# A change to a kernel

A Trainium2 kernel in Tile. Each change is traced through the code before it is run; then its result is given, and at the end why.

## The inputs

From the reference program:

~~~python
D_MODEL = 4096
BATCH = 1
SEQ = 256
DEPTH = 1
GRID_W = 64
CTX_LEN = 256
HEAD_DIM = 128
D_ATT = D_MODEL // 2
N_Q_HEADS = D_ATT // HEAD_DIM
N_KV_HEADS = N_Q_HEADS // 4
Q_PER_KV = N_Q_HEADS // N_KV_HEADS
D_KV = N_KV_HEADS * HEAD_DIM
D_LRU = D_MODEL // 2
LRU_BLOCKS = 16
LRU_BLOCK_DIM = D_LRU // LRU_BLOCKS
CONV_WIDTH = 4
CONV_PAD = (2, 1)
LRU_C = 8.0
ROPE_THETA = 10000.0
Q_BLOCK = 128
D_MIX = D_ATT + D_LRU
D_IN = D_ATT + 2 * D_KV + D_ATT + D_LRU + D_LRU
SPLITS = (D_ATT, D_ATT + D_KV, D_ATT + 2 * D_KV, 2 * D_ATT + 2 * D_KV, 2 * D_ATT + 2 * D_KV + D_LRU)
EPS = 1e-6
kernel_name = "hymba_rglru_gqa_dit_layer"
_drawn_inputs = setup_inputs
def setup_inputs(seed: int = 0) -> dict:
    key = jax.random.key(seed)
    ks = jax.random.split(key, 20)
    f32 = jnp.float32
    nrm = lambda k, shape, s: jax.random.normal(k, shape, f32) * s
    a0 = jax.random.uniform(ks[16], (DEPTH, 2, D_LRU), f32, 0.9, 0.999)
    a_base = a0 ** (1.0 / LRU_C)
    lam = jnp.log(a_base) - jnp.log1p(-a_base)
    return {
        "x": nrm(ks[0], (BATCH, SEQ, D_MODEL), 1.0),
        "c": nrm(ks[1], (BATCH, D_MODEL), 1.0),
        "ctx": nrm(ks[2], (BATCH, CTX_LEN, D_MODEL), 1.0),
        "c_ctx": nrm(ks[3], (D_MODEL,), 1.0),
        "w_ada": nrm(ks[4], (DEPTH, D_MODEL, 3 * D_MODEL), D_MODEL ** -0.5),
        "b_ada": nrm(ks[5], (DEPTH, 3 * D_MODEL), 0.01),
        "norm_w": 1.0 + nrm(ks[6], (DEPTH, D_MODEL), 0.01),
        "w_in": nrm(ks[7], (DEPTH, D_MODEL, D_IN), D_MODEL ** -0.5),
        "q_norm_w": 1.0 + nrm(ks[8], (DEPTH, HEAD_DIM), 0.01),
        "k_norm_w": 1.0 + nrm(ks[9], (DEPTH, HEAD_DIM), 0.01),
        "conv_w": nrm(ks[10], (DEPTH, CONV_WIDTH, D_LRU), CONV_WIDTH ** -0.5),
        "conv_b": nrm(ks[11], (DEPTH, D_LRU), 0.01),
        "lru_wa": nrm(ks[12], (DEPTH, 2, LRU_BLOCKS, LRU_BLOCK_DIM, LRU_BLOCK_DIM), LRU_BLOCK_DIM ** -0.5),
        "lru_ba": nrm(ks[13], (DEPTH, 2, D_LRU), 0.01),
        "lru_wx": nrm(ks[14], (DEPTH, 2, LRU_BLOCKS, LRU_BLOCK_DIM, LRU_BLOCK_DIM), LRU_BLOCK_DIM ** -0.5),
        "lru_bx": nrm(ks[15], (DEPTH, 2, D_LRU), 0.01),
        "lru_lambda": lam,
        "out_norm_att": 1.0 + nrm(ks[17], (DEPTH, D_ATT), 0.01),
        "out_norm_lru": 1.0 + nrm(ks[18], (DEPTH, D_LRU), 0.01),
        "w_out": nrm(ks[19], (DEPTH, D_MIX, D_MODEL), D_MIX ** -0.5),
    }
def setup_inputs(seed=0):
    import zlib
    import numpy as np
    out = dict(_drawn_inputs(seed))
    spreads = {}
    factors = {'b_ada': 4.221,
     'norm_w': 8.0,
     'q_norm_w': 8.0,
     'k_norm_w': 8.0,
     'conv_b': 8.0,
     'lru_ba': 64.0,
     'lru_bx': 64.0,
     'out_norm_att': 63.911,
     'out_norm_lru': 63.83}
    for name, (base, spread) in spreads.items():
        noise = np.random.default_rng([zlib.crc32(name.encode()), seed]).standard_normal(out[name].shape)
        drawn = base * np.exp(spread * noise) if base else spread * noise
        out[name] = __import__('jax').numpy.asarray(drawn.astype(out[name].dtype))
    for name, factor in factors.items():
        out[name] = (out[name] * factor).astype(out[name].dtype)
    return out
~~~

## The kernel

This version passes the check below. Parts that the changes do not touch are left out, as marked.

~~~python
import math
from contextlib import ExitStack
import concourse.bass as bass
import concourse.tile as tile
from concourse import mybir
from concourse._compat import with_exitstack
F32 = mybir.dt.float32
F32R = mybir.dt.float32r
AF = mybir.ActivationFunctionType
ALU = mybir.AluOpType
AX = mybir.AxisListType
D = 4096
SEQ = 256
CTX = 256
NT = SEQ + CTX
KT = D // 128
G = 4
NG = KT // G
HD = 128
NKV = 4
QPK = 4
NH = 16
D_ATT = 2048
D_KV = 512
D_LRU = 2048
NB = 16
EPS = 1e-6
C_Q, C_K, C_V, C_GA, C_XL, C_GL = 0, 2048, 2560, 3072, 5120, 7168
RAW = 6
MOD_V = 0
GATE_EVENTS = (28, 4, 4, 4, 4, 2, 2, 2, 2, 4, 4, 2, 0, 11, 11, 11, 11, 11, 11, 11, 5)
NCONST = 128 + 2 + 4 * 128
@with_exitstack
def kernel_body(
    ctx: ExitStack,
    tc: tile.TileContext,
    x: bass.AP,
    c: bass.AP,
    cx: bass.AP,
    c_ctx: bass.AP,
    w_ada: bass.AP,
    b_ada: bass.AP,
    norm_w: bass.AP,
# ... lines 44 to 54 left out
    out_norm_lru: bass.AP,
    w_out: bass.AP,
    consts: bass.AP,
    out: bass.AP,
):
    nc = tc.nc
    V, S, T = nc.vector, nc.scalar, nc.tensor
    cp = ctx.enter_context(tc.tile_pool(name="cp", bufs=1))
    h4 = ctx.enter_context(tc.tile_pool(name="h4", bufs=22))
    a8 = ctx.enter_context(tc.tile_pool(name="a8", bufs=6))
    rawp = ctx.enter_context(tc.tile_pool(name="rawp", bufs=RAW))
    hlp = ctx.enter_context(tc.tile_pool(name="hlp", bufs=6))
    lrp = ctx.enter_context(tc.tile_pool(name="lrp", bufs=4))
    t2p = ctx.enter_context(tc.tile_pool(name="t2p", bufs=4))
    gap = ctx.enter_context(tc.tile_pool(name="gap", bufs=1))
    smp = ctx.enter_context(tc.tile_pool(name="smp", bufs=2))
    drp = ctx.enter_context(tc.tile_pool(name="drp", bufs=1, space=bass.MemoryType.DRAM))
    psp = ctx.enter_context(tc.tile_pool(name="psp", bufs=8, space=bass.MemoryType.PSUM))
    ctx.enter_context(tc.manual_schedule())
    def h4t(shape, dt=F32):
        return h4.tile(shape, dt, tag="h4", name="h4t")
    def a8t(shape, dt=F32):
        return a8.tile(shape, dt, tag="a8", name="a8t")
    def t2t(shape, dt=F32):
        return t2p.tile(shape, dt, tag="t2", name="t2t")
    def lrt(shape, dt=F32):
        return lrp.tile(shape, dt, tag="lr", name="lrt")
    def bank():
        return psp.tile([128, 512], F32, tag="ps", name="ps")
    events = []
    def ev(fn, *loads):
        return (fn, loads)
    def play():
        loads = [l for _, ls in events for l in ls]
        tiles, nxt = [], 0
        for fn, ls in events:
            while nxt < len(loads) and len(tiles) < RAW:
                shape, src = loads[nxt]
                raw = rawp.tile(shape, F32, tag="raw", name="raw")
                nc.sync.dma_start(raw, src)
                tiles.append(raw)
                nxt += 1
            mine, tiles = tiles[: len(ls)], tiles[len(ls) :]
            fn(*mine)
    def skew(items, stages):
        out_ = []
        for t in range(len(items) + len(stages) - 1):
            def step(t=t):
                for s in reversed(range(len(stages))):
                    if 0 <= t - s < len(items):
                        stages[s](items[t - s])
            out_.append(ev(step))
        return out_
    def spread(steps, sides):
        total = sum(len(p) for _, p in steps)
        done = [0] * len(sides)
        at = 0
        for pre, pieces in steps:
            events.extend(pre)
            for p in pieces:
                events.append(p)
                at += 1
                for i, (lst, a, b) in enumerate(sides):
                    want = int(len(lst) * min(max((at / total - a) / (b - a), 0.0), 1.0) + 1e-6)
                    events.extend(lst[done[i] : want])
                    done[i] = max(want, done[i])
        for i, (lst, a, b) in enumerate(sides):
            events.extend(lst[done[i] :])
    con = cp.tile([128, 130], F32, name="con")
    ident = con[:, 0:128]
    sel = con[:, 128:130]
    epsc = cp.tile([128, 1], F32, name="epsc")
    ones_c = cp.tile([128, 1], F32, name="ones_c")
    par_t = lrt([128, 512])
    par = par_t[:, 0:384].rearrange("p (i n) -> p i n", i=3)
    cin = par_t[:, 384 : 384 + 2 * KT].rearrange("p (v k) -> p v k", v=2)
    nc.sync.dma_start(cin[:, 0, :], c[0].rearrange("(p k) -> p k", p=128))
    nc.sync.dma_start(cin[:, 1, :], c_ctx.rearrange("(p k) -> p k", p=128))
    sc32 = [lrt([128, KT // 2, 32]) for _ in range(2)]
    sc = cp.tile([128, 2, KT], F32, name="sc")
    tnh = smp.tile([128, 2, KT], F32, tag="cs", bufs=1, name="tnh")
    for i in range(2):
        V.memset(sc32[i], 0.0)
    V.memset(epsc, EPS)
    V.memset(ones_c, 1.0)
    V.memset(par, 0.0)
    S.activation(tnh, cin, AF.Tanh, scale=0.5)
    V.scalar_tensor_tensor(out=tnh, in0=tnh, scalar=1.0, in1=cin, op0=ALU.add, op1=ALU.mult)
    V.tensor_scalar_mul(sc, tnh, 0.5)
    for i in range(2):
        for v in range(2):
            V.tensor_copy(sc32[i][:, :, v], sc[:, v, KT // 2 * i : KT // 2 * i + KT // 2])
    root = cp.tile([128, 1], F32, name="root")
    S.activation(root, epsc, AF.Sqrt)
    parT = cp.tile([128, 3, 128], F32, name="parT")
# ... lines 150 to 155 left out
    lp = cp.tile([128, 2, 32], F32, name="lp")
    rope = cp.tile([128, 2, 2, 128], F32, name="rope")
    gT = cp.tile([128, KT], F32, name="gT")
    st = cp.tile([128, 4, NG], F32, name="st")
    rs = cp.tile([128, 4], F32, name="rs")
    xg, cg = [], []
    def load_stream(dst, src):
        for g in range(NG):
            a = h4t([128, 2, 512])
            nc.sync.dma_start(a, src[0, :, 512 * g : 512 * g + 512].rearrange("(t p) d -> p t d", p=128))
            dst.append(a)
    def load_first_params():
        nc.sync.dma_start(con, consts[:, 0:130])
        nc.sync.dma_start(par[0:96, 0, :], b_ada[0].rearrange("(j p) -> j p", p=128))
        nc.sync.dma_start(par[96:128, 0, :], norm_w[0].rearrange("(j p) -> j p", p=128))
    def load_params():
        nc.sync.dma_start(par[0:16, 1, :], out_norm_att[0].rearrange("(j p) -> j p", p=128))
        nc.sync.dma_start(par[16:32, 1, :], out_norm_lru[0].rearrange("(j p) -> j p", p=128))
        nc.sync.dma_start(par[32:48, 1, :], conv_b[0].rearrange("(j p) -> j p", p=128))
        nc.sync.dma_start(par[48:112, 1, :], conv_w[0].rearrange("k (j p) -> (k j) p", p=128))
        nc.sync.dma_start(par[112:113, 1, :], k_norm_w)
        nc.sync.dma_start(par[0:32, 2, :], lru_ba[0].rearrange("d (j p) -> (d j) p", p=128))
        nc.sync.dma_start(par[32:64, 2, :], lru_bx[0].rearrange("d (j p) -> (d j) p", p=128))
        nc.sync.dma_start(par[64:96, 2, :], lru_lambda[0].rearrange("d (j p) -> (d j) p", p=128))
    def row_stat(s, tiles, g):
        for t in range(2):
            j = t2t([128, 512])
            S.activation(j, tiles[g][:, t], AF.Square, accum_out=st[:, 2 * s + t, g : g + 1])
    def row_rstd(s):
        r = rs[:, 2 * s : 2 * s + 2]
        V.reduce_sum(out=r, in_=st[:, 2 * s : 2 * s + 2], axis=AX.X)
        S.activation(r, r, AF.Sqrt, bias=epsc, scale=1.0 / D)
        V.reciprocal(out=r, in_=r)
    def params(*rows):
        pp = bank()
        for i in rows:
            T.transpose(pp[:, 128 * i : 128 * i + 128], par[:, i, :], ident)
        V.tensor_copy(parT[:, rows[0] : rows[-1] + 1], pp[:, 128 * rows[0] : 128 * rows[-1] + 128].rearrange("p (i n) -> p i n", n=128))
        if rows[0] == 0:
            V.tensor_scalar_add(b_sc, b_sc, 1.0)
        else:
            V.tensor_scalar_mul(parT[:, 2, 0:64], parT[:, 2, 0:64], 0.5)
            V.tensor_scalar_mul(parT[:, 1, 0:32], parT[:, 1, 0:32], 0.5)
    def decay():
        tl = smp.tile([128, 4, 32], F32, tag="cs", bufs=1, name="tl")
# ... lines 201 to 206 left out
        V.tensor_tensor(out=tl[:, 2], in0=tl[:, 1], in1=tl[:, 1], op=ALU.mult)
        V.memset(tl[:, 3], 1.0 / 17.0)
        for k in (15, 13, 11, 9, 7, 5, 3, 1):
            V.tensor_tensor(out=tl[:, 3], in0=tl[:, 3], in1=tl[:, 2], op=ALU.mult)
            V.tensor_scalar_add(tl[:, 3], tl[:, 3], 1.0 / k)
        V.tensor_tensor(out=tl[:, 3], in0=tl[:, 3], in1=tl[:, 1], op=ALU.mult)
        V.tensor_scalar(out=tl[:, 0], in0=tl[:, 0], scalar1=0.0, scalar2=4.0, op0=ALU.max, op1=ALU.mult)
        V.scalar_tensor_tensor(out=lp[:, 0], in0=tl[:, 3], scalar=8.0, in1=tl[:, 0], op0=ALU.mult, op1=ALU.add)
        V.tensor_scalar_mul(lp[:, 1], lp[:, 0], -1.0)
    def rope_events(w):
        tabs = []
        def load():
            tab = lrt([128, 2, 2, 128])
            nc.sync.dma_start(tab.rearrange("p t f d -> p (t f d)"), consts[:, 130:642])
            tabs.append(tab)
            for t in range(2):
                nc.sync.dma_start(rope[:, t, 0], w.to_broadcast([128, 128]))
                rv = rope[:, t, 1].rearrange("p (a h f) -> p a h f", a=2, h=2)
                wv = w.rearrange("o (a h f) -> o a h f", a=2, h=2)
                for a in range(2):
                    for h in range(2):
                        nc.sync.dma_start(rv[:, a, h], wv[:, a, 1 - h].to_broadcast([128, 32]))
        def mul():
            V.tensor_tensor(out=rope, in0=rope, in1=tabs[0], op=ALU.mult)
        return [ev(load), ev(mul)]
    def mod_events(k0, nk, out_):
        n = 128 * nk
        step = 1024 // n
        quads = KT // 4
        evs = []
        for part, col0 in enumerate((128 * k0, D + 128 * k0)):
            on_v = MOD_V if part == 1 and nk == G else 0
            v_quads = [(quads * (2 * i + 1)) // (2 * on_v) for i in range(on_v)]
            p_quads = [q for q in range(quads) if q not in v_quads]
            src = w_ada[0, :, col0 : col0 + n].rearrange("(p k) n -> p k n", p=128)
            d = {}
            def on_vector(w, k, first, d=d, step=step, n=n):
                if first:
                    d["acc"] = [lrt([128, n]) for _ in range(2)]
                for v in range(2):
                    a = d["acc"][v]
                    for i in range(step):
                        s_ = sc[:, v, k + i : k + i + 1]
                        if first and i == 0:
                            V.tensor_scalar_mul(a, w[:, i], s_)
                        else:
                            V.scalar_tensor_tensor(out=a, in0=w[:, i], scalar=s_, in1=a, op0=ALU.mult, op1=ALU.add)
            def on_tensor(*ws, k, d=d, step=step, n=n, p_quads=p_quads):
                if k == 4 * p_quads[0]:
                    d["ps"] = bank()[:, 0:n]
                for i in range(step * len(ws)):
                    quad, q = divmod(k + i, 4)
                    T.matmul(
                        d["ps"][32 * q : 32 * q + 32, :],
                        sc32[(k + i) // (KT // 2)][:, (k + i) % (KT // 2)],
                        ws[i // step][:, i % step],
                        start=quad == p_quads[0],
# ... lines 264 to 266 left out
            k = 0
            while k < KT:
                quad = k // 4
                if quad in v_quads:
                    for kk in range(k, k + 4, step):
                        evs.append(ev(lambda w, kk=kk, f=on_vector, first=kk == 4 * v_quads[0]: f(w, kk, first),
                                      ([128, step, n], src[:, kk : kk + step])))
                    k += 4
                else:
                    m = max(4, step)
                    evs.append(ev(lambda *ws, k=k, f=on_tensor: f(*ws, k=k),
                                  *(([128, step, n], src[:, kk : kk + step]) for kk in range(k, k + m, step))))
                    k += m
            def row(d=d, n=n):
                r = t2t([128, n])
                S.copy(r, d["ps"])
                out_.append((r, d.get("acc")))
            if part == 0:
                evs.append(row)
            else:
                evs.append(row)
        return [e if isinstance(e, tuple) else ev(e) for e in evs]
    hx, hc = [None] * NG, [None] * NG
    abs_ = {}
    def coeff_events(k0, nk, rows):
        d = {}
        def sums():
            po = d["po"] = bank()
            for i, (row, acc) in enumerate(rows):
                for j in range(nk):
                    o, b = 8 * i + 2 * j, slice(128 * j, 128 * j + 128)
                    T.matmul(po[:, o : o + 2], row[:, b], sel, start=True, stop=acc is None, skip_group_check=True)
                    if acc is not None:
                        for v in range(2):
                            T.matmul(po[:, o + v : o + v + 1], acc[v][:, b], ones_c, start=False, stop=v == 1, skip_group_check=True)
        def fin():
            pv = d["po"][:, 0:16].rearrange("p (i j v) -> p i j v", i=2, v=2)[:, :, 0:nk]
            ab = smp.tile([128, 2, G, 2], F32, tag="ab", name="ab")[:, :, 0:nk]
            js = slice(k0, k0 + nk)
            V.tensor_tensor(out=ab[:, 0], in0=pv[:, 0], in1=b_sh[:, js].unsqueeze(2).to_broadcast([128, nk, 2]), op=ALU.add)
            V.tensor_tensor(out=ab[:, 1], in0=pv[:, 1], in1=b_sc[:, js].unsqueeze(2).to_broadcast([128, nk, 2]), op=ALU.add)
            V.tensor_tensor(out=ab[:, 1], in0=ab[:, 1], in1=nw[:, js].unsqueeze(2).to_broadcast([128, nk, 2]), op=ALU.mult)
            abs_[k0] = ab
        return [ev(sums), ev(fin)]
    def scale_rows(k0, nk, ss=(0, 1)):
        g, b = k0 // G, slice(128 * (k0 % G), 128 * (k0 % G + nk))
        for s in ss:
            xs = (xg, cg)[s][g]
            for t in range(2):
                S.activation(xs[:, t, b], xs[:, t, b], AF.Copy, scale=rs[:, 2 * s + t : 2 * s + t + 1])
    def prep_events(k0, nk, ss=(0, 1)):
        d = {}
        def turn(i):
            g, k = divmod(k0 + i, G)
            for s in ss:
                hh_ = (hx, hc)[s]
                if hh_[g] is None:
                    hh_[g] = [h4t([128, G, 256], F32R) for _ in range(2)]
            pt = d["pt", i] = bank()
            for s in ss:
                for t in range(2):
                    j = 2 * s + t
                    T.transpose(pt[:, 128 * j : 128 * j + 128], (xg, cg)[s][g][:, t, 128 * k : 128 * k + 128], ident)
        def modulate(i):
            g, k = divmod(k0 + i, G)
            ht = d["ht", i] = t2t([128, 2, 256])
            pt = d["pt", i]
            for s in ss:
                f = dict(scale=abs_[k0][:, 1, i, s : s + 1], bias=abs_[k0][:, 0, i, s : s + 1])
                S.activation(ht[:, s], pt[:, 256 * s : 256 * s + 256], AF.Identity, **f)
                S.activation((hx, hc)[s][g][0][:, k], pt[:, 256 * s : 256 * s + 256], AF.Identity, **f)
        def rest(i):
            g, k = divmod(k0 + i, G)
            for s in ss:
                hh = (hx, hc)[s][g]
                V.tensor_tensor(out=hh[1][:, k], in0=d["ht", i][:, s], in1=hh[0][:, k].bitcast(F32), op=ALU.subtract)
        return [ev(lambda: scale_rows(k0, nk, ss))] + skew(list(range(nk)), [turn, modulate, rest])
    units = []
    def unit(w_l, k0, kw, c0, cw):
        units.append(dict(load=([128, kw, cw], w_l[128 * k0 : 128 * (k0 + kw), c0 : c0 + cw].rearrange("(k p) n -> p k n", p=128))))
        return len(units) - 1
    def conv(u):
        if u >= len(units):
            return []
        shape, _ = units[u]["load"]
        def split(raw):
            hi = hlp.tile(shape, F32R, tag="hl", name="whi")
            lo = hlp.tile(shape, F32R, tag="hl", name="wlo")
            S.copy(hi, raw)
            V.tensor_tensor(out=lo, in0=raw, in1=hi.bitcast(F32), op=ALU.subtract)
            units[u]["hl"] = (hi, lo)
        return [ev(split, units[u]["load"])]
    def W(u, k, c, n):
        return tuple(p[:, k, c : c + n] for p in units[u]["hl"])
    accs = {}
    def acc_tile(name):
        if name not in accs:
            accs[name] = a8t([128, 4, 512])
        return accs[name]
    def accum(a, ps, k0):
        if k0 == 0:
            V.tensor_copy(a, ps)
        else:
            V.tensor_tensor(out=a, in0=ps, in1=a, op=ALU.add)
    pending = []
    def flush():
        for f in pending:
            f()
        pending.clear()
    def piece(mms, done=None):
        def go():
            mms()
            flush()
            if done is not None:
                pending.append(done)
        return ev(go)
    def kv_pieces(u, k0, nk, cw, c0, s, parts):
        hh_ = (hx, hc)[s]
        out_ = []
# ... lines 386 to 401 left out
            def done(d=d, name=name, cb=cb):
                accum(acc_tile(name)[:, 2 * s : 2 * s + 2, cb : cb + 256], d["ps"].rearrange("p (t n) -> p t n", t=2), k0)
# ... lines 404 to 406 left out
                def both(mms=mms):
                    mms(0)
                    mms(1)
# ... lines 410 to 412 left out
        out_ = []
        for pr in pairs:
            d = {}
            def mms(i0, i1, d=d, pr=pr):
                if i0 == 0:
                    d["ps"] = bank()
                for i in range(i0, i1):
                    g, k = divmod(k0 + i, G)
                    for z in range(3):
                        for j, (cc, b, s) in enumerate(pr):
                            hi, lo = (p[:, k] for p in (hx, hc)[s][g])
                            wh, wl = W(u, i, cc, 128)
                            a, b_ = ((wh, hi), (wh, lo), (wl, hi))[z]
                            f, e = i == 0 and z == 0 and j == 0, i == nk - 1 and z == 2 and j == 1
                            T.matmul(d["ps"][:, 256 * j : 256 * j + 256], a, b_, start=f, stop=e, skip_group_check=True)
            def done(d=d, pr=pr):
                b, s = pr[0][1:]
                a = acc_tile(f"l{b // 4}")
                if pr[0][2] != pr[1][2]:
                    accum(a[:, b % 4], d["ps"], k0)
                else:
                    accum(a[:, b % 4 : b % 4 + 2, 256 * s : 256 * s + 256], d["ps"].rearrange("p (b t) -> p b t", b=2), k0)
# ... lines 435 to 441 left out
    for k0, nk in groups:
# ... lines 443 to 446 left out
        )
    def group_steps(gi, ss):
        k0, nk = groups[gi]
        cw = 1024 // nk
# ... lines 451 to 465 left out
    def with_conv(steps, ahead=2):
        return [(conv(u + ahead), pieces) for u, pieces in steps]
# ... lines 468 to 471 left out
    def first_loads():
        load_first_params()
        load_stream(xg, x)
    events.append(ev(load_first_params))
    events.extend(first[:2])
    events.append(ev(lambda: load_stream(xg, x)))
    events.extend(first[2:5])
    events.append(ev(lambda: (load_stream(cg, cx), load_params())))
    events.extend(first[5:])
    events.append(ev(lambda: params(0)))
    events.extend(rows_ev)
    events.extend(coeff_events(*groups[0], rows0))
    for g in range(NG):
        events.append(ev(lambda g=g: row_stat(0, xg, g)))
    events.append(ev(lambda: row_rstd(0)))
    events.extend(prep_events(*groups[0], (0,)))
    for u in range(3):
        events.extend(conv(u))
    spread([([], p) for _, p in group_steps(0, (0,))], [([ev(lambda g=g: row_stat(1, cg, g)) for g in range(NG)], 0.0, 1.0)])
    events.append(ev(flush))
    events.append(ev(lambda: row_rstd(1)))
    events.extend(prep_events(*groups[0], (1,)))
    gate_q = []
    for gi, gr in enumerate(groups):
        sides = []
        if gi + 1 < len(groups):
            nxt = groups[gi + 1]
            rows = []
# ... lines 500 to 502 left out
        if gi == 1:
            sides.append(([ev(lambda: (params(1, 2), decay()))] + rope_events(k_norm_w), 0.2, 1.0))
        if gi == len(groups) - 1:
            sides.append((gate_q, 0.0, 1.0))
        if gi == 0:
            st0 = group_steps(0, (1,))
            spread([([], st0[0][1]), (conv(3), st0[1][1]), (conv(4), st0[2][1])], sides)
        elif gi == len(groups) - 1:
            last_group = (group_steps(gi, (0, 1)), sides)
        else:
            spread(with_conv(group_steps(gi, (0, 1))), sides)
    def gate_events(j):
        d = {}
        src = w_ada[0, :, 2 * D + 512 * j : 2 * D + 512 * j + 512].rearrange("(p k) n -> p k n", p=128)
        def mul(w, k):
            if k == 0:
                d["acc"] = gap.tile([128, 512], F32, tag="ga", name="gacc")
            for i in range(2):
                s_ = sc[:, 0, k + i : k + i + 1]
                if k + i == 0:
                    V.tensor_scalar_mul(d["acc"], w[:, i], s_)
                else:
                    V.scalar_tensor_tensor(out=d["acc"], in0=w[:, i], scalar=s_, in1=d["acc"], op0=ALU.mult, op1=ALU.add)
        def sums():
            d["pg"] = bank()
            for i in range(4):
                T.matmul(d["pg"][:, i : i + 1], d["acc"][:, 128 * i : 128 * i + 128], ones_c, start=True, stop=True)
        def fin():
            V.tensor_tensor(out=gT[:, 4 * j : 4 * j + 4], in0=d["pg"][:, 0:4], in1=b_ga[:, 4 * j : 4 * j + 4], op=ALU.add)
        return [ev(lambda w, k=k: mul(w, k), ([128, 2, 512], src[:, k : k + 2])) for k in range(0, KT, 2)] + [ev(sums), ev(fin)]
    gate_all = [e for j in range(8) for e in gate_events(j)]
    gate_at = [0]
    def gate_some(i):
        a = gate_at[0]
        gate_at[0] = a + GATE_EVENTS[i]
        return gate_all[a : gate_at[0]]
    gate_q.extend(gate_some(0))
    q_units = [[[unit(w_in[0], G * g + 2 * h, 2, C_Q + 512 * j, 512) for h in range(2)] for g in range(NG)] for j in range(4)]
    def gate_units(c0):
        return [[[unit(w_in[0], G * g, G, c0 + 512 * j + 256 * h, 256) for h in range(2)] for g in range(NG)] for j in range(4)]
    ga_units, gl_units = gate_units(C_GA), gate_units(C_GL)
    o_units = [[[unit(w_out[0], G * g + 2 * h, 2, 512 * j, 512) for h in range(2)] for g in range(NG)] for j in range(8)]
    spread(with_conv(last_group[0]), last_group[1])
    xl_d = drp.tile([4, 128, 4, 512], F32, name="xl_d")
    def spill():
        for i in range(4):
            nc.sync.dma_start(xl_d[i], accs[f"l{i}"])
            accs[f"l{i}"] = None
    def rows_steps(us, left, done):
        ps = []
        steps = []
        for g in range(NG):
            for h in range(2):
                u = us[g][h]
                def mms(t, u=u, g=g, h=h):
                    if g == 0 and h == 0:
                        ps.append(bank())
                    tk = slice(128 * t, 128 * t + 128)
                    for i in range(2):
                        hi, lo = (p[:, 2 * h + i, tk] for p in left[g])
                        wh, wl = W(u, i, 0, 512)
                        f, e = g == 0 and h == 0 and i == 0, g == NG - 1 and h == 1 and i == 1
                        T.matmul(ps[t], hi, wh, start=f, stop=False)
                        T.matmul(ps[t], hi, wl, start=False, stop=False)
                        T.matmul(ps[t], lo, wh, start=False, stop=e)
                end = g == NG - 1 and h == 1
                steps.append([u, [
                    piece(lambda mms=mms: mms(0), (lambda: done(0, ps)) if end else None),
                    piece(lambda mms=mms: mms(1), (lambda: done(1, ps)) if end else None),
                ]])
        return steps
    def cols_steps(us, done):
        ps = []
        steps = []
        for g in range(NG):
            for h in range(2):
                u = us[g][h]
                def mms(m, u=u, g=g, h=h):
                    if g == 0 and m == 0:
                        ps.append(bank())
                    o = ps[h][:, 256 * m : 256 * m + 256]
                    for k in range(G):
                        hi, lo = (p[:, k] for p in hx[g])
                        wh, wl = W(u, k, 128 * m, 128)
                        f, e = g == 0 and k == 0 and m == 0, g == NG - 1 and k == G - 1 and m == 1
                        T.matmul(o, wh, hi, start=f, stop=False, skip_group_check=True)
                        T.matmul(o, wh, lo, start=False, stop=False, skip_group_check=True)
                        T.matmul(o, wl, hi, start=False, stop=e, skip_group_check=True)
                end = g == NG - 1
                steps.append([u, [
                    piece(lambda mms=mms: mms(0)),
                    piece(lambda mms=mms: mms(1), (lambda h=h: done(h, ps[h])) if end else None),
                ]])
        return steps
    def norm_cols(ss):
        S.activation(ss, ss, AF.Sqrt, bias=epsc, scale=1.0 / HD)
        V.reciprocal(out=ss, in_=ss)
    def sum_squares(src, ss):
        for n in range(4):
            j = t2t([128, 128])
            S.activation(j, src[:, n], AF.Square, accum_out=ss[:, n : n + 1])
    def scale_heads(src, ss, dst):
        V.tensor_tensor(out=dst, in0=src, in1=ss.unsqueeze(2).to_broadcast([128, 4, 128]), op=ALU.mult)
    def rotate(a, t):
        o = t2t([128, 4, 128])
        av = a.rearrange("p n (a h f) -> p n a h f", a=2, h=2)
        ov = o.rearrange("p n (a h f) -> p n a h f", a=2, h=2)
        sv = rope[:, t, 1].rearrange("p (a h f) -> p a h f", a=2, h=2)
        for ax in range(2):
            for h in range(2):
                V.tensor_tensor(
                    out=ov[:, :, ax, h], in0=av[:, :, ax, 1 - h],
                    in1=sv[:, ax, h].unsqueeze(1).to_broadcast([128, 4, 32]), op=ALU.mult,
                )
        V.tensor_tensor(out=a, in0=a, in1=rope[:, t, 0].unsqueeze(1).to_broadcast([128, 4, 128]), op=ALU.mult)
        V.tensor_tensor(out=a, in0=a, in1=o, op=ALU.add)
    res = {}
    def key_events():
        d = {}
        def kv(t):
            return accs["k"][:, t].rearrange("p (n d) -> p n d", n=4)
        def start():
            d["ss"] = smp.tile([128, 4, 4], F32, tag="ss", name="ss")
            for t in range(4):
                sum_squares(kv(t), d["ss"][:, t])
        def norm():
            norm_cols(d["ss"])
        def mul(t):
            scale_heads(kv(t), d["ss"][:, t], kv(t))
            if t < 2:
                rotate(kv(t), t)
        def turn(t):
            d["pt", t] = bank()
            for n in range(4):
                T.transpose(d["pt", t][:, 128 * n : 128 * n + 128], kv(t)[:, n], ident)
        def put(t):
            if t == 0:
                res["kT"] = a8t([128, 4, 512])
            dst = res["kT"][:, :, 128 * t : 128 * t + 128]
            src = d["pt", t].rearrange("p (n k) -> p n k", n=4)
            if t < 2:
                S.copy(dst, src)
            else:
                S.activation(dst, src, AF.Copy, scale=kwc)
        return [ev(start), ev(norm)] + skew([0, 1, 2, 3], [mul, turn, put])
    att = [None, None]
    scale = HD ** -0.5
    def q_head_events(j, ps):
        d = {}
        def pv(t):
            return ps[t].rearrange("p (n d) -> p n d", n=4)
        def start():
            d["ss"] = smp.tile([128, 4, 4], F32, tag="ss", name="ss")
            for t in range(2):
                sum_squares(pv(t), d["ss"][:, t])
        def norm():
            norm_cols(d["ss"][:, 0:2])
        def mul():
            d["aa"] = [t2t([128, 4, 128]) for _ in range(2)]
            for t in range(2):
                scale_heads(pv(t), d["ss"][:, t], d["aa"][t])
        def turn(t):
            d["pt", t] = bank()
            for n in range(4):
                T.transpose(d["pt", t][:, 128 * n : 128 * n + 128], d["aa"][t][:, n], ident)
        def put(t):
            if t == 0:
                res["qT"] = h4t([128, 4, 256])
            S.copy(res["qT"][:, :, 128 * t : 128 * t + 128], d["pt", t].rearrange("p (n k) -> p n k", n=4))
        return [ev(start), ev(norm), ev(mul)] + skew([0, 1], [lambda t: rotate(d["aa"][t], t), turn, put])
    def attend_events(kv):
        d = {}
        def scores(it):
            b, h = it
            if it == (0, 0) and kv % 2 == 0:
                att[kv // 2] = a8t([128, 8, 256])
            d["sc", it] = bank()
            T.matmul(d["sc", it], res["qT"][:, h, 128 * b : 128 * b + 128], res["kT"][:, kv], start=True, stop=True)
        def softmax(it):
            mx = d["mx", it] = smp.tile([128, 2], F32, tag="mx", bufs=3, name="mx")
            V.reduce_max(out=mx[:, 0:1], in_=d["sc", it], axis=AX.X)
            V.tensor_scalar_mul(mx[:, 0:1], mx[:, 0:1], -scale)
            p = d["p", it] = t2t([128, 512])
            S.activation(p, d["sc", it], AF.Exp, bias=mx[:, 0:1], scale=scale, accum_out=mx[:, 1:2])
        def weigh(it):
            mx = d["mx", it]
            V.reciprocal(out=mx[:, 1:2], in_=mx[:, 1:2])
            V.tensor_scalar_mul(d["p", it], d["p", it], mx[:, 1:2])
        def turn(it):
            pt = d["pt", it] = bank()
            for k in range(4):
                T.transpose(pt[:, 128 * k : 128 * k + 128], d["p", it][:, 128 * k : 128 * k + 128], ident)
        def put(it):
            b, h = it
            if h % 2 == 0:
                d["pT", b, h // 2] = h4t([128, 4, 2, 128])
            S.copy(d["pT", b, h // 2][:, :, h % 2], d["pt", it].rearrange("p (k q) -> p k q", k=4))
        def values(it):
            b, h = it
            if h % 2 == 0:
                return
            i = h // 2
            if i == 0:
                d["po", b] = bank()
            for k in range(4):
                T.matmul(
                    d["po", b][:, 256 * i : 256 * i + 256], accs["v"][:, k, 128 * kv : 128 * kv + 128],
                    d["pT", b, i][:, k].rearrange("p h q -> p (h q)"), start=i == 0 and k == 0, stop=i == 1 and k == 3,
                    skip_group_check=True,
                )
        def keep(it):
            b, h = it
            if h != 3:
                return
            po = d["po", b].rearrange("p (h q) -> p h q", h=4)
            S.copy(att[kv // 2][:, 4 * (kv % 2) : 4 * (kv % 2) + 4, 128 * b : 128 * b + 128], po)
            sm = post[:, 1024 + 512 * b : 1024 + 512 * b + 512]
            if kv == 0:
                S.activation(sm, d["po", b], AF.Square)
            else:
                d["sq", b] = t2t([128, 512])
                S.activation(d["sq", b], d["po", b], AF.Square)
        def gather(it):
            b, h = it
            if h == 3 and kv > 0:
                sm = post[:, 1024 + 512 * b : 1024 + 512 * b + 512]
                V.tensor_tensor(out=sm, in0=sm, in1=d["sq", b], op=ALU.add)
        return skew([(b, h) for b in range(2) for h in range(4)], [scores, softmax, weigh, turn, put, values, keep, gather])
    def rstd_att_events():
        d = {}
        def sums():
            d["ps"] = bank()
            for b in range(2):
                for h in range(4):
                    T.matmul(
                        d["ps"][:, 128 * b : 128 * b + 128], ones, post[:, 1024 + 512 * b + 128 * h : 1024 + 512 * b + 128 * h + 128],
                        start=b == 0 and h == 0, stop=b == 1 and h == 3, skip_group_check=True,
                    )
        return [ev(sums), ev(lambda: rstd(d["ps"][:, 0:256], D_ATT, r_att))]
    def rstd(ps, n, r):
        S.activation(r, ps, AF.Sqrt, bias=epsc, scale=1.0 / n)
        V.reciprocal(out=r, in_=r)
    lru = [None, None]
    lw = {}
    def lru_load(n):
        if n >= NB:
            return
        wg = lrt([128, 2, 2, 128])
        for z, wz in enumerate((lru_wa, lru_wx)):
            nc.sync.dma_start(wg[:, :, z], wz[0, :, n].rearrange("d i j -> i d j"))
        xin = lrt([128, 2, 256])
        nc.sync.dma_start(xin, xl_d[n // 4, :, n % 4].rearrange("p (s t) -> p s t", s=2))
        lw[n] = wg, xin
    def lru_events(n):
        d = {}
        nn = slice(n, n + 1)
        def conv1():
            if n % 8 == 0:
                lru[n // 8] = a8t([128, 8, 256])
            wg, xin = lw[n]
            u = d["u"] = lrt([128, 2, 256])
            S.activation(u, xin, AF.Identity, scale=cvw[2][:, nn], bias=cvb[:, nn])
            for k, (a, b) in ((1, (slice(1, 256), slice(0, 255))), (0, (slice(2, 256), slice(0, 254))), (3, (slice(0, 255), slice(1, 256)))):
                V.scalar_tensor_tensor(out=u[:, :, a], in0=xin[:, :, b], scalar=cvw[k][:, nn], in1=u[:, :, a], op0=ALU.mult, op1=ALU.add)
        def uf():
            return d["u"].rearrange("p s t -> p (s t)")
        def gate(r, z):
            d["g", z] = bank()
            T.matmul(d["g", z], lw[n][0][:, r, z], uf(), start=True, stop=True)
        def q(r):
            return slice(16 * r + n, 16 * r + n + 1)
        def tha(r):
            S.activation(d["TH"][:, r], d["g", 0], AF.Tanh, scale=0.5, bias=hba[:, q(r)])
        def thx(r):
            S.activation(d["TI"][:, r], d["g", 1], AF.Tanh, scale=0.5, bias=hbx[:, q(r)])
            S.activation(d["A"][:, r], d["TH"][:, r], AF.Exp, scale=lp[:, 1, q(r)], bias=lp[:, 1, q(r)])
            S.activation(d["TH"][:, r], d["TH"][:, r], AF.Tanh, scale=lp[:, 0, q(r)], bias=lp[:, 0, q(r)])
        def square(r):
            d["sq"] = t2t([128, 512])
            S.activation(d["sq"], d["A"][:, r], AF.Square)
        def gain(r):
            V.scalar_tensor_tensor(out=d["TH"][:, r], in0=d["sq"], scalar=1.0, in1=d["TH"][:, r], op0=ALU.add, op1=ALU.mult)
        def s2():
            gate(0, 0)
        def s3():
            d["A"], d["TH"], d["TI"] = (h4t([128, 2, 512]) for _ in range(3))
            tha(0)
            gate(0, 1)
        def s4():
            thx(0)
            gate(1, 0)
        def s5():
            lru_load(n + 1)
            square(0)
            tha(1)
            gate(1, 1)
        def s6():
            gain(0)
            thx(1)
            square(1)
        def s7():
            gain(1)
            V.scalar_tensor_tensor(
                out=d["TI"], in0=d["TI"], scalar=1.0, in1=uf().unsqueeze(1).to_broadcast([128, 2, 512]), op0=ALU.add, op1=ALU.mult
            )
        def s8():
            S.activation(d["TH"], d["TH"], AF.Sqrt, scale=0.25)
        def s9():
            V.tensor_tensor(out=d["TI"], in0=d["TI"], in1=d["TH"], op=ALU.mult)
        def s10():
            A, B, H = d["A"], d["TI"], d["TH"]
            for r in range(2):
                cs, xs = ((slice(256, 512), slice(0, 256)), (slice(511, 255, -1), slice(255, None, -1)))[r]
                last = slice(511, 512) if r == 0 else slice(256, 257)
                V.tensor_tensor_scan(out=H[:, r, cs], data0=A[:, r, cs], data1=B[:, r, cs], initial=0.0, op0=ALU.mult, op1=ALU.add)
                V.tensor_tensor_scan(out=H[:, r, xs], data0=A[:, r, xs], data1=B[:, r, xs], initial=H[:, r, last], op0=ALU.mult, op1=ALU.add)
        def s11():
            o = lru[n // 8][:, n % 8]
            V.tensor_tensor(out=o, in0=d["TH"][:, 0, 0:256], in1=d["TH"][:, 1, 0:256], op=ALU.add)
            if n == 0:
                S.activation(sm_l, o, AF.Square)
            else:
                d["sq"] = t2t([128, 256])
                S.activation(d["sq"], o, AF.Square)
        def s12():
            if n:
                V.tensor_tensor(out=sm_l, in0=sm_l, in1=d["sq"], op=ALU.add)
        return [ev(f) for f in (conv1, s2, s3, s4, s5, s6, s7, s8, s9, s10, s11, s12)]
    def rstd_lru_events():
        d = {}
        def sums():
            d["ps"] = bank()
            T.matmul(d["ps"][:, 0:256], ones, sm_l, start=True, stop=True)
        return [ev(sums), ev(lambda: rstd(d["ps"][:, 0:256], D_LRU, r_lru))]
    def gate_done(j, dst, onw):
        def done(h, ps):
            for m in range(2):
                o = ps[:, 256 * m : 256 * m + 256]
                sg = t2t([128, 256])
                n = 4 * j + 2 * h + m
                S.activation(sg, o, AF.Tanh, scale=0.5)
                V.scalar_tensor_tensor(out=sg, in0=sg, scalar=1.0, in1=o, op0=ALU.add, op1=ALU.mult)
                a = dst[n // 8][:, n % 8]
                V.scalar_tensor_tensor(out=a, in0=a, scalar=onw[:, n : n + 1], in1=sg, op0=ALU.mult, op1=ALU.mult)
        return done
    mh = [None] * 8
    def mixed_events(r):
        def src():
            return (att + lru)[r // 2][:, 4 * (r % 2) : 4 * (r % 2) + 4]
        def mul():
            rb = (r_att if r < 4 else r_lru).unsqueeze(1).to_broadcast([128, 4, 256])
            V.tensor_tensor(out=src(), in0=src(), in1=rb, op=ALU.mult)
        def high():
            mh[r] = h4t([128, 4, 256], F32R), h4t([128, 4, 256], F32R)
            S.copy(mh[r][0], src())
        def low():
            V.tensor_tensor(out=mh[r][1], in0=src(), in1=mh[r][0].bitcast(F32), op=ALU.subtract)
        return [ev(mul), ev(high), ev(low)]
    post_t = []
    class Post:
        def __getitem__(self, i):
            return post_t[0][i]
    post = Post()
    def make_post():
        post_t.append(a8t([128, 2048]))
        V.memset(ones, 1.0)
    class Late:
        pass
    def start_post():
        nonlocal ones, r_att, r_lru, sm_l
        t = a8t([128, 2048])
        post_t.append(t)
        ones, r_att, r_lru, sm_l = t[:, 0:128], t[:, 128:384], t[:, 384:640], t[:, 640:896]
        V.memset(ones, 1.0)
    ones = r_att = r_lru = sm_l = None
    lru_all = [e for n in range(NB) for e in lru_events(n)]
    n_lru = len(lru_all)
    cuts = [n_lru * i // 9 for i in range(10)]
    def lru_some(i):
        return lru_all[cuts[i] : cuts[i + 1]]
    q_ps = []
    att_side = []
    for j in range(4):
        hold = []
        sides = [(gate_some(1 + j), 0.0, 1.0)]
        if j == 0:
            sides.append(([ev(spill)] + key_events() + [ev(start_post)] + rope_events(q_norm_w) + [ev(lambda: lru_load(0))], 0.05, 0.9))
        else:
            sides.append((att_side, 0.0, 1.0))
            sides.append((lru_some(j - 1), 0.0, 1.0))
        def q_done(t, ps, hold=hold):
            if t == 0:
                hold.extend(ps)
        spread(with_conv(rows_steps(q_units[j], hx, q_done)), sides)
        class Ps:
            def __init__(self, h):
                self.h = h
            def __getitem__(self, t):
                return self.h[t]
# ... lines 902 to 920 left out
    def out_events(j, d):
        def load():
            d["xr"] = a8t([128, 2, 512])
            nc.sync.dma_start(d["xr"], x[0, :, 512 * j : 512 * j + 512].rearrange("(t p) d -> p t d", p=128))
        def turn():
            d["pg"] = bank()
            for i in range(4):
                n = 4 * j + i
                T.matmul(d["pg"][:, 128 * i : 128 * i + 128], gT[:, n : n + 1].to_broadcast([128, 128]), ident, start=True, stop=True)
        def put():
            d["gb"] = t2t([128, 512])
            S.copy(d["gb"], d["pg"])
        return [ev(load), ev(turn), ev(put)]
    for j in range(8):
        d = {}
        def o_done(t, ps, j=j, d=d):
            o = t2t([128, 512])
            V.tensor_tensor(out=o, in0=ps[t], in1=d["gb"], op=ALU.mult)
            V.tensor_tensor(out=d["xr"][:, t], in0=d["xr"][:, t], in1=o, op=ALU.add)
            stores.append(lambda: nc.sync.dma_start(out[0, 128 * t : 128 * t + 128, 512 * j : 512 * j + 512], d["xr"][:, t]))
# ... lines 941 to 944 left out
        def store():
            for f in stores:
                f()
            stores.clear()
# ... lines 949 to 953 left out
_INS = ["x", "c", "ctx", "c_ctx", "w_ada", "b_ada", "norm_w", "w_in", "q_norm_w", "k_norm_w", "conv_w", "conv_b",
        "lru_wa", "lru_ba", "lru_wx", "lru_bx", "lru_lambda", "out_norm_att", "out_norm_lru", "w_out"]
_OUTS = [((1, 256, 4096), "float32")]
# ... lines 957 to 969 left out
    tab = np.stack([full_c.reshape(2, 128, 128), full_s.reshape(2, 128, 128)], axis=1)
    con[:, 130:642] = tab.transpose(2, 0, 1, 3).reshape(128, 512)
    return con
def kernel(**inputs):
# ... lines 974 to 980 left out
    for name in _INS + ["shape_consts"]:
        a = _np.ascontiguousarray(inputs[name] if name in inputs else _shape_constants())
        arrays[f"in_{name}_dram"] = a
        args.append(nc.dram_tensor(f"in_{name}_dram", a.shape, _mybir.dt.from_np(a.dtype), kind="ExternalInput").ap())
    for i, (shape, dtype) in enumerate(_OUTS):
        dt = _mybir.dt.from_np(_np.dtype(dtype))
        args.append(nc.dram_tensor(f"out_{i}_dram", shape, dt, kind="ExternalOutput").ap())
# ... lines 988 to 993 left out
~~~

## The check

Each version is built for the chip and then run in the instruction-level simulator with its race detector on. The run must end, and the outputs must be finite and agree with the reference within bounds. A version can fail by a data race, a semaphore race, a deadlock, NaN or inf, wrong values, a read of memory that it has not written, or a refusal by the build. The simulator fills memory that was never written with NaN and refuses most reads of bytes that still belong to an earlier tile. Tile gives a tile its slot at its first write; tiles of one tag take their slots in the order in which the code first writes them, while other ready work may be reordered; a deadlock over slots is found when the kernel is built.

## Change 1, to the kernel above

~~~diff
--- before.py
+++ after.py
@@ -96,15 +96,19 @@
                 nxt += 1
             mine, tiles = tiles[: len(ls)], tiles[len(ls) :]
             fn(*mine)
-    def skew(items, stages):
+    def skew(items, stages, every=1, at=None):
+        at = at or list(range(len(stages)))
         out_ = []
-        for t in range(len(items) + len(stages) - 1):
+        for t in range(every * (len(items) - 1) + at[-1] + 1):
             def step(t=t):
-                for s in reversed(range(len(stages))):
-                    if 0 <= t - s < len(items):
-                        stages[s](items[t - s])
+                for f, a in reversed(list(zip(stages, at))):
+                    i, r = divmod(t - a, every)
+                    if r == 0 and 0 <= i < len(items):
+                        f(items[i])
             out_.append(ev(step))
         return out_
+    def idle(n):
+        return [ev(lambda: None) for _ in range(n)]
     def spread(steps, sides):
         total = sum(len(p) for _, p in steps)
         done = [0] * len(sides)
@@ -530,7 +534,13 @@
         def fin():
             V.tensor_tensor(out=gT[:, 4 * j : 4 * j + 4], in0=d["pg"][:, 0:4], in1=b_ga[:, 4 * j : 4 * j + 4], op=ALU.add)
         return [ev(lambda w, k=k: mul(w, k), ([128, 2, 512], src[:, k : k + 2])) for k in range(0, KT, 2)] + [ev(sums), ev(fin)]
-    gate_all = [e for j in range(8) for e in gate_events(j)]
+    gate_all = []
+    late = []
+    for j in range(8):
+        g_ = gate_events(j)
+        gate_all += g_[:1] + late[:1] + g_[1:2] + late[1:] + g_[2:16]
+        late = g_[16:]
+    gate_all += late
     gate_at = [0]
     def gate_some(i):
         a = gate_at[0]
@@ -644,7 +654,7 @@
                 S.copy(dst, src)
             else:
                 S.activation(dst, src, AF.Copy, scale=kwc)
-        return [ev(start), ev(norm)] + skew([0, 1, 2, 3], [mul, turn, put])
+        return [ev(start), ev(norm)] + skew([0, 1, 2, 3], [mul, turn, put], every=3, at=[0, 2, 3])
     att = [None, None]
     scale = HD ** -0.5
     def q_head_events(j, ps):
@@ -657,19 +667,18 @@
                 sum_squares(pv(t), d["ss"][:, t])
         def norm():
             norm_cols(d["ss"][:, 0:2])
-        def mul():
-            d["aa"] = [t2t([128, 4, 128]) for _ in range(2)]
-            for t in range(2):
-                scale_heads(pv(t), d["ss"][:, t], d["aa"][t])
+        def mul(t):
+            d["aa", t] = t2t([128, 4, 128])
+            scale_heads(pv(t), d["ss"][:, t], d["aa", t])
         def turn(t):
             d["pt", t] = bank()
             for n in range(4):
-                T.transpose(d["pt", t][:, 128 * n : 128 * n + 128], d["aa"][t][:, n], ident)
+                T.transpose(d["pt", t][:, 128 * n : 128 * n + 128], d["aa", t][:, n], ident)
         def put(t):
             if t == 0:
                 res["qT"] = h4t([128, 4, 256])
             S.copy(res["qT"][:, :, 128 * t : 128 * t + 128], d["pt", t].rearrange("p (n k) -> p n k", n=4))
-        return [ev(start), ev(norm), ev(mul)] + skew([0, 1], [lambda t: rotate(d["aa"][t], t), turn, put])
+        return [ev(start), ev(norm)] + skew([0, 1], [mul, lambda t: rotate(d["aa", t], t), turn, put], at=[0, 1, 3, 4]) + idle(1)
     def attend_events(kv):
         d = {}
         def scores(it):
@@ -727,7 +736,7 @@
             if h == 3 and kv > 0:
                 sm = post[:, 1024 + 512 * b : 1024 + 512 * b + 512]
                 V.tensor_tensor(out=sm, in0=sm, in1=d["sq", b], op=ALU.add)
-        return skew([(b, h) for b in range(2) for h in range(4)], [scores, softmax, weigh, turn, put, values, keep, gather])
+        return skew([(b, h) for b in range(2) for h in range(4)], [scores, softmax, weigh, turn, put, values, keep, gather], every=2, at=[0, 1, 2, 4, 5, 6, 7, 8])
     def rstd_att_events():
         d = {}
         def sums():
@@ -828,6 +837,15 @@
             if n:
                 V.tensor_tensor(out=sm_l, in0=sm_l, in1=d["sq"], op=ALU.add)
         return [ev(f) for f in (conv1, s2, s3, s4, s5, s6, s7, s8, s9, s10, s11, s12)]
+    def lru_order():
+        evs = [lru_events(n) for n in range(NB)]
+        out_ = [evs[0][0]] + idle(2)
+        for n in range(NB):
+            out_ += evs[n][1:8]
+            if n + 1 < NB:
+                out_ += [evs[n + 1][0]]
+            out_ += evs[n][8:]
+        return out_
     def rstd_lru_events():
         d = {}
         def sums():
@@ -875,7 +893,7 @@
         ones, r_att, r_lru, sm_l = t[:, 0:128], t[:, 128:384], t[:, 384:640], t[:, 640:896]
         V.memset(ones, 1.0)
     ones = r_att = r_lru = sm_l = None
-    lru_all = [e for n in range(NB) for e in lru_events(n)]
+    lru_all = lru_order()
     n_lru = len(lru_all)
     cuts = [n_lru * i // 9 for i in range(10)]
     def lru_some(i):
~~~

### Trace

1. The diff, hunk by hunk.
 - `skew` gains `every` and `at`, and `idle(n)` adds empty events. Neither touches a buffer.
 - `gate_all` is rebuilt. Each column block's `sums` and `fin` move behind the first multiplies of the next block. This touches pool `gap` (tag "ga", `bufs=1`), one PSUM bank per block, and `gT`.
 - `key_events` runs `mul, turn, put` with `every=3, at=[0, 2, 3]`.
 - `q_head_events` makes `mul` per `t`, with key `d["aa", t]`, offsets 0, 1, 3, 4 and one idle event. It touches tags `t2`, `ps` and `h4`.
 - `attend_events` runs with `every=2` and offsets 0, 1, 2, 4, 5, 6, 7, 8. It touches tags `ps`, `t2`, `mx`, `h4` and `a8`.
 - `lru_order` places `conv1` of block n+1 after `s8` of block n. It touches tags `lr` and `a8`.
 - `lru_all = lru_order()`.

2. `skew` arithmetic. With the defaults, `at` is 0..S-1 and the trip count is `(len(items) - 1) + (S - 1) + 1`, the old `len(items) + len(stages) - 1`. `divmod(t - a, 1)` gives `r == 0`, so defaults are unchanged. For keys, the count is 3*3 + 3 + 1 = 13: item 0 runs at 0, 2, 3 and item 3 at 9, 11, 12, so all run. For attention, the count is 2*7 + 8 + 1 = 23, and item 7's `gather` is at 22, the last step. No stage is lost.

3. Key stages. Item 1's `mul` is at t=3, the same step as item 0's `put`. `mul` rewrites `kv(t)` in place and `turn` reads it two events later, so each item keeps its order. `put(0)` creates `res["kT"]` before `put(1)` at t=6 uses it. The `ss` tile's last reader is `mul(3)`, and no key event after `start` asks for another.

4. Query stages. Does every `d["aa", t]` exist before it is read? `mul(0)` is at 0, `rotate` at 1, `turn` at 3, `put` at 4; for t=1 these are 1, 2, 4, 5. The t2 requests come in the order aa0, o0, aa1, o1, which is four tiles for four slots. `o0` is finished inside `rotate`, so a later request need not wait for `turn(0)`. The input `ps[1]` is held one event longer than before; that is one bank for one event.

5. Attention stages. `p` is written at 2i+1 and last read by `turn` at 2i+4, so at most two are live from this stream. `mx` is written at 2i+1 and last read by `weigh` (the normaliser) at 2i+2, within three slots. `values` at 2i+6 follows `put` at 2i+5 for the same item, so `d["pT", b, i]` is filled before it is used. `keep` follows `values`, and `gather` follows `keep`.

6. LRU order. `evs[n][1:8]` is s2 to s8, then `conv1` of n+1, then s9 to s12. `conv1(n+1)` needs `lw[n+1]`, which `lru_load(n + 1)` sets in `s5` of block n, before it. In the `lr` tag at s5, block n holds wg, xin (already consumed) and u; the new wg takes the fourth slot and the new xin takes the consumed xin's. The new `u` can then take the old wg's slot, whose last reader `gate(1, 1)` stands in s5 as well. `lru[1]` is requested four events earlier than before, at `conv1(8)`; `s11(7)` still indexes `lru[0]`. The list holds 194 events and `cuts` covers all of them.

7. The gate list, by index. Block 0 gives 16 multiplies at 0–15. Block 1 gives its multiply `k=0` at 16, `sums` of block 0 at 17, the second multiply at 18, `fin` of block 0 at 19, then 20–33. Block j's first multiply is at 18j - 2 and `sums` of j-1 at 18j - 1. The total is 144, and `GATE_EVENTS` also sums to 144, so none is dropped.

8. What does the first multiply touch? `if k == 0: d["acc"] = gap.tile([128, 512], F32, tag="ga", name="gacc")`, then `V.tensor_scalar_mul(d["acc"], ...)`. The pool is `tile_pool(name="gap", bufs=1)`. The new tile's first write therefore needs the only slot, which still belongs to block j-1's `acc`. That tile's last reader is `T.matmul(d["pg"][:, i : i + 1], d["acc"][...], ones_c, ...)` in `sums`, now written after the new tile's first write. So the VectorE multiply must wait for a TensorE instruction placed later in the code. In the old list `sums` preceded the next block's first multiply, so one slot was enough.

9. Could TensorE simply run ahead and free the slot? That depends on what stands between the two events. Indices 34 (first multiply of block 2) and 35 (`sums` of block 1) fall in `gate_some(2)`: `GATE_EVENTS` starts 28, 4, 4, so chunk 2 is 32–35. It is a side of the query loop at j=1, `(gate_some(1 + j), 0.0, 1.0)`. `rows_steps` has 8*2 = 16 steps of two pieces, 32 pieces in all. `spread` releases `int(4 * at / 32)` events: index 34 appears after piece 24 and index 35 after piece 32. Eight pieces lie between them.

10. The first piece after 34 belongs to step 12, and `with_conv` puts `conv(u + 2)` before it. That event issues `V.tensor_tensor(out=lo, in0=raw, in1=hi.bitcast(F32), ...)` for step 14's unit. Step 14 is pieces 29 and 30, whose matmuls use `wl` and so need that VectorE write. The orders are then:
 - VectorE: first multiply of block 2, ..., `lo` of step 14.
 - TensorE: pieces 25–28, pieces 29–30 (need that `lo`), pieces 31–32, `sums` of block 1.
 The multiply waits for the slot, the slot for `sums`, `sums` for pieces 29–30 ahead of it, those for `lo`, and `lo` stands behind the multiply. That is a closed cycle if both queues follow the code.

11. Is the code order binding? The body enters `tc.manual_schedule()`, so each engine's order is taken as written. The Trainium skill says the VectorE queue is strict FIFO and that MATMULs start and complete in program order, so neither these VectorE instructions nor these MATMULs overtake one another at run time. Only a build that pulled `sums` forward, or moved `lo` ahead of the multiply, would break the cycle; the name of the schedule speaks against that.

12. Other pairs. Indices 16 and 17 lie in the first 28 events, over the last group, whose piece count rests on `group_steps`, partly left out. Indices 52 and 53 lie in chunk 9, whose consumer is not printed. The pair of step 9 is enough. No race arises in its place, because Tile makes the new tile wait for the old one's readers.

13. Weighing. The skews, the query keys and the LRU order hold. The gate list asks for a second accumulator in a one-slot pool before the first is read, with VectorE work that TensorE needs in between. The forecast is a slot deadlock found at the build, met before any value is computed. The remaining doubt is whether the build may reorder across engines under this schedule.

Verdict before the run: it deadlocks (chance of passing: 8 in 100).

### Result

The version deadlocked.

~~~text
DeadlockException: Deadlock detected!
Tile gacc_8833 (needed by I-8834, InstTensorScalarPtr from kernel.py::527) is waiting for a slot of tag 'ga' of pool 'gap' (bufs=1); all of that tag's slots are held by gacc_7696.
Tile raw_8836 (needed by I-8837, InstDMACopy from kernel.py::94) is waiting for a slot of tag 'raw' (without tag= or offset=, a tile's tag is its name) of pool 'rawp' (bufs=6); all of that tag's slots are held by raw_8650, raw_8675, raw_8689, raw_8727, raw_8771, raw_8806.
If the tiles on a line above must be live at the same time, raise bufs= for their tag or give some of them another tag.
  line 1006, in kernel: with _tile.TileContext(nc) as tc:
~~~

## Trying a fix

Steps 8 to 10 found it: gacc_8833 is the next block's accumulator, gacc_7696 the one still owed to `sums`; the six raw tiles follow from the stall. `sums` must precede the reuse. A second `gap` slot adds 2048 bytes, while printed tiles already fill about 207.75 of 208 KiB.

~~~diff
--- before.py
+++ after.py
@@ -539,5 +539,5 @@
     for j in range(8):
         g_ = gate_events(j)
-        gate_all += g_[:1] + late[:1] + g_[1:2] + late[1:] + g_[2:16]
+        gate_all += late[:1] + g_[:2] + late[1:] + g_[2:16]
         late = g_[16:]
     gate_all += late
~~~

Each `sums` now stands before the next `acc` is first written, so one slot serves. The list keeps 144 events, and `fin` stays two multiplies behind. The bank `pg` is held one event longer; block 1's spans events 34 to 37, across two query loops. With two row banks, scores, transpose, `po` and one LRU gate, that makes seven of eight. The remaining risk is a slot shortage in the skewed attention or LRU order that this deadlock hid. Chance of passing: 85 in 100.

The patched version passed the check.

The run confirms that with `sums` first one `ga` slot serves, and that no second fault shows; the patched version was not run on a chip. The patch cures the fault. It gives up the delay of `sums` behind the next block's multiply and keeps that of `fin`. The seven banks and the SBUF total rest partly on left-out lines, and a second `gap` slot was not tried.

## Why change 1 failed

The rule comes from the code and the message: with one slot, the old tile's last reader must be able to run before the new tile's first write. Before the change each block's list ended in `sums` and `fin`, so that reader always stood ahead of the next block's first multiply. The message does not say which block's pair is stuck.

On a chip. The build stops while the instructions are being ordered, so no program exists and nothing reaches a chip.

The trace in hindsight. The forecast was right. Steps 8 to 10 decided it: the second `gacc` is written before `sums` has read the first, with one slot and VectorE work that TensorE needs in between. The counts of steps 7, 9 and 10 hold. The result settles step 11's doubt: the build did not pull `sums` forward. It does not settle whether the stuck pair is the one of blocks 1 and 2, since step 12 left the earlier pair to `group_steps`, partly left out. The raw queue in the message was not traced. The patched version passed with the skews and the LRU order kept, which agrees with steps 2 to 6 but tests none of those hunks alone.

To carry over. When interleaved work moves a tile's last reader behind the next first write of the same tag, count the live tiles against `bufs`. Where they exceed it, check whether the reader, or any work ahead of it on its engine, depends directly or through other engines on the blocked write or on work queued behind that write.
